# Two-layer gated transformer trunk with neighbourhood and grouped-query attention

A Trainium2 kernel in Tile, and a series of changes to it. Each change is traced through the code, then its result is given.

The kernel runs two layers over 768 tokens held feature-major, and most matrix products are built from float32r high and low parts on TensorE into PSUM. Weight chunks are consumed by `token_chunk` and `feat_chunk`, whose bodies go through `step`; after each body, `step` issues deferred closures, then attention work from `slots`, then modulation work from `side`. The two attention branches are timetables of small stages: scores, softmax on VectorE and ScalarE, TensorE transposes, the product with the values, and an evacuation into `oa` or `ob`. Most intermediates live in 24 single-buffer tags handed out by `galloc` and returned by `gfree`. Dependencies between engines are generated from tile accesses, so what the author controls is the order in which the code issues writes and reads.

## The inputs

The reference program's inputs, by name, type and shape:

~~~text
x_prompt: float32 [1, 512, 1024]
x_sample: float32 [1, 256, 1024]
c_prompt: float32 [1, 1024]
c_sample: float32 [1, 1024]
norm_g: float32 [2, 1024]
w_ada: float32 [2, 1024, 3072]
b_ada: float32 [2, 3072]
w_in: float32 [2, 1024, 5376]
b_gate: float32 [2, 2048]
rpb: float32 [2, 8, 15, 31]
q_norm_g: float32 [2, 64]
k_norm_g: float32 [2, 64]
w_pa: float32 [2, 512, 1024]
w_pb: float32 [2, 512, 1024]
w_out: float32 [2, 1024, 1024]
final_g: float32 [1024]
~~~

## The kernel

This version passes the check below. Parts that the changes do not touch are left out, as marked.

~~~python
from contextlib import ExitStack
import concourse.bass as bass
import concourse.tile as tile
from concourse import mybir
from concourse._compat import with_exitstack
F32 = mybir.dt.float32
F32R = mybir.dt.float32r
BF16 = mybir.dt.bfloat16
I32 = mybir.dt.int32
AF = mybir.ActivationFunctionType
ALU = mybir.AluOpType
AX = mybir.AxisListType
D = 1024
KC = 8
NP = 512
NS = 256
NT = NP + NS
DEPTH = 2
EPS = 1e-6
NGEN = 24
RPB_LEN = 1184
@with_exitstack
def trunk(ctx: ExitStack, tc: tile.TileContext, xT, wst, wad, vec, gain, trig, mask, eye, rpb, yT):
    nc = tc.nc
    A, V, G, T, S = nc.scalar, nc.vector, nc.gpsimd, nc.tensor, nc.sync
    const = ctx.enter_context(tc.tile_pool(name="const", bufs=1))
    hidp = ctx.enter_context(tc.tile_pool(name="hidp", bufs=1))
    wp = ctx.enter_context(tc.tile_pool(name="wp", bufs=2))
    vp = ctx.enter_context(tc.tile_pool(name="vp", bufs=2))
    genp = ctx.enter_context(tc.tile_pool(name="genp", bufs=1))
    ppool = ctx.enter_context(tc.tile_pool(name="ppool", bufs=4))
    ptp = ctx.enter_context(tc.tile_pool(name="ptp", bufs=2))
    up = ctx.enter_context(tc.tile_pool(name="up", bufs=1))
    bmp = ctx.enter_context(tc.tile_pool(name="bmp", bufs=2))
    smp = ctx.enter_context(tc.tile_pool(name="smp", bufs=6))
    drp = ctx.enter_context(tc.tile_pool(name="drp", bufs=1, space=bass.MemoryType.DRAM))
    ps_acc = ctx.enter_context(tc.tile_pool(name="ps_acc", bufs=3, space=bass.MemoryType.PSUM))
    ps_s = ctx.enter_context(tc.tile_pool(name="ps_s", bufs=2, space=bass.MemoryType.PSUM))
    ps_t = ctx.enter_context(tc.tile_pool(name="ps_t", bufs=2, space=bass.MemoryType.PSUM))
    ps_o = ctx.enter_context(tc.tile_pool(name="ps_o", bufs=1, space=bass.MemoryType.PSUM))
    ident = const.tile([128, 128], F32, name="ident")
    ones = const.tile([128, 128], F32, name="ones")
    masks = const.tile([128, 4, 256], BF16, name="masks")
    vecs = const.tile([128, 120], F32, name="vecs")
    cst = const.tile([128, 160], F32R, name="cst")
    csil = const.tile([128, 3, 16], F32, name="csil")
    ada_sc = const.tile([128, 8, 2], F32, name="ada_sc")
    ada_t = {}
    for l in range(DEPTH):
        for k in ("a", "shift", "gate"):
            ada_t[l, k] = const.tile([128, 8, 2], F32, name=f"ada_{k}{l}")
    bgh = const.tile([128, 32], F32, name="bgh")
    def v_c():
        return vecs[:, 0:16]
    def v_ng(l):
        return vecs[:, 16 + 8 * l:24 + 8 * l]
    def v_bada(l, s):
        o = 32 + 24 * l + 8 * s
        return vecs[:, o:o + 8]
    v_fg = vecs[:, 112:120]
    def pitch(ap):
        return ap.ap[0]
    def mm(out, lhsT, rhs, start, stop):
        T.matmul(out=out, lhsT=lhsT, rhs=rhs, start=start, stop=stop, skip_group_check=True)
    free = [f"g{i}" for i in range(NGEN)]
    owner = {}
    def galloc(shape, dtype, name):
        tag = free.pop(0)
        t = genp.tile(shape, dtype, tag=tag, name=name)
        owner[id(t)] = (tag, t)
        return t
    def gfree(t):
        tag, _ = owner.pop(id(t))
        free.append(tag)
# ... lines 75 to 81 left out
    srate = [0.5]
    def defer(k, fn):
        later.setdefault(step_no[0] + k, []).append(fn)
    def run_later():
        for fn in later.pop(step_no[0], []):
            fn()
    def slot_one():
        for fn in slots.pop(0):
            fn()
    def step(fn):
        fn()
        step_no[0] += 1
        run_later()
        if slots:
            credit[0] += rate[0]
            while credit[0] >= 1.0 and slots:
                credit[0] -= 1.0
                slot_one()
        else:
            credit[0] = 0.0
        if side:
            scredit[0] += srate[0]
            while scredit[0] >= 1.0 and side:
                scredit[0] -= 1.0
                side_one()
        else:
            scredit[0] = 0.0
    def side_one():
        for fn in side.pop(0):
            fn()
    def flush_later():
        while later:
            step_no[0] += 1
            run_later()
# ... lines 116 to 119 left out
    def w_load(upto):
        while loaded[0] < min(upto, n_half):
            i = loaded[0]
            r = wp.tile([128, 1024], F32, tag="raw", name="raw")
            S.dma_start(out=r, in_=wst[i])
            raws[i] = r
            loaded[0] += 1
# ... lines 127 to 129 left out
    def plan_chunk(name, nh):
        chunk_of[name] = (pos[0], nh)
        for k in range(nh):
            splits.append((name, k))
        pos[0] += nh
    done_split = [0]
    def split_one():
# ... lines 137 to 141 left out
        if k == 0:
            wts[name] = (
                wp.tile([128, 8, 256], F32R, tag="whi", name="whi"),
                wp.tile([128, 8, 256], F32R, tag="wlo", name="wlo"),
# ... lines 146 to 154 left out
    def need_split(name):
        a, n = chunk_of[name]
        while done_split[0] < a + n:
            split_one()
    def ahead(name, at):
        a, n = chunk_of[name]
        nxt = a + n
        if done_split[0] <= nxt + 1 and done_split[0] >= nxt and nxt < len(splits):
            nm = splits[nxt][0]
            nn = chunk_of[nm][1]
            if done_split[0] < nxt + nn:
                split_one()
    hid = {}
    def make_hid(l, xs):
        rb = rms_bc(xs)
        pend = []
        for k in range(KC):
            x = xs[k]
            hi = hidp.tile([128, NT], F32R, tag=f"hh{k}", name=f"hh{k}")
            lo = hidp.tile([128, NT], F32R, tag=f"hl{k}", name=f"hl{k}")
# ... lines 175 to 186 left out
    def hid_lo(l, k, t1, hi, lo):
        for g, (o, n) in enumerate(((0, NP), (NP, NS))):
            V.scalar_tensor_tensor(
                out=lo[:, o:o + n], in0=t1[:, o:o + n], scalar=ada_t[l, "shift"][:, k, g:g + 1],
                in1=hi[:, o:o + n].bitcast(F32), op0=ALU.add, op1=ALU.subtract)
        gfree(t1)
    sq_state = {}
    def sumsq_add(k, x):
        if k == 0:
            a = galloc([128, NT], F32, "ssq")
            sq_state["a"] = a
            A.activation(out=a, in_=x, func=AF.Square)
        else:
            q = galloc([128, NT], F32, "sq")
            A.activation(out=q, in_=x, func=AF.Square)
            V.tensor_add(out=sq_state["a"], in0=sq_state["a"], in1=q)
            gfree(q)
    def newton(x, n):
        y = smp.tile([128, n], F32, tag=f"ny{n}", name="ny", bufs=1)
        a = smp.tile([128, n], F32, tag=f"na{n}", name="na", bufs=1)
# ... lines 207 to 216 left out
    def filler(n):
        for _ in range(n):
            if fill:
                for fn in fill.pop(0):
                    fn()
    def rms_bc(xs):
        acc = sq_state.pop("a")
        filler(3)
        ps = ps_t.tile([128, 6], F32, tag="t", name="ssps")
# ... lines 226 to 228 left out
        ms = smp.tile([128, 6], F32, tag="ms", name="ms")
# ... lines 230 to 233 left out
        rb = [ps_s.tile([128, NP], F32, tag="s", name="rbp"), ps_s.tile([128, NS], F32, tag="s", name="rbs")]
# ... lines 235 to 263 left out
    def ada_rows(l, sec, i, acc, n):
        rows = smp.tile([4, 256], F32, tag="rows", name="rows", bufs=1)
        A.activation(out=rows[0:n, :], in_=acc[0:n, :], func=AF.Copy)
        return rows
    def ada_col(l, sec, i, rows, n):
        if i == 0:
            ada_cols[l, sec] = (const.tile([128, 8, 4], F32, tag="adacols", name="adacols", bufs=2), n)
        cols = ada_cols[l, sec][0]
        pt = ps_t.tile([128, 2, 4], F32, tag="t", name="adat")
# ... lines 273 to 277 left out
    def ada_slots(l, sec, split, alloc, free_, ahead_):
        out = [[] for _ in range(16 + ahead_ + 4)]
        raw = {}
        hl = {}
        cell = {}
        n = 4 if split else 2
        def load(k):
            raw[k] = alloc("raw", [128, 2, 256], F32)
            S.dma_start(out=raw[k], in_=wad[l, sec, k])
        def cut(k):
            h = alloc("hi", [128, 2, 256], F32R)
            lo = alloc("lo", [128, 2, 256], F32R)
            A.activation(out=h, in_=raw[k], func=AF.Copy)
            V.tensor_sub(out=lo, in0=raw[k], in1=h.bitcast(F32))
            free_(raw.pop(k))
            hl[k] = (h, lo)
        def mul(k):
            i, q = divmod(k, 4)
            if q == 0:
                cell[i] = ps_o.tile([128, 256], F32, tag="o", name="adap")
            acc = cell[i]
            for j in range(2):
                kc = 2 * q + j
                if split:
                    h, lo = hl[k]
                    mm(acc, cst[:, 4 * kc:4 * kc + 128], h[:, j, :], kc == 0, False)
                    mm(acc, cst[:, 4 * kc:4 * kc + 128], lo[:, j, :], False, kc == KC - 1)
                else:
                    mm(acc[0:2, :], csil[:, 2, 2 * kc:2 * kc + 2], raw[k][:, j, :], kc == 0, kc == KC - 1)
            if split:
                for t in hl.pop(k):
                    free_(t)
            else:
                free_(raw.pop(k))
        def rows_(i):
            cell[i, "r"] = ada_rows(l, sec, i, cell.pop(i), n)
        def col_(i):
            ada_col(l, sec, i, cell.pop((i, "r")), n)
        for k in range(16):
            out[k].append(lambda k=k: load(k))
# ... lines 318 to 324 left out
    def pool_alloc(kind, shape, dtype):
        if kind == "raw":
            return ppool.tile(shape, dtype, tag="p", name="adaraw")
        return ptp.tile(shape, dtype, tag="pth" if kind == "hi" else "ptl", name="adasplit")
    def gen_alloc(kind, shape, dtype):
        return galloc(shape, dtype, "ada" + kind)
    def token_chunk(name, evac, kouter=False):
        need_split(name)
        hi, lo = wts.pop(name)
        def mms(out, i, k, st):
            hh, hl = hid[k]
            sl = slice(128 * i, 128 * i + 128)
            mm(out, hh[:, sl], hi[:, k, :], st, False)
            mm(out, hh[:, sl], lo[:, k, :], False, False)
            mm(out, hl[:, sl], hi[:, k, :], False, k == KC - 1)
        if kouter:
            accs = [ps_acc.tile([128, 2, 256], F32, tag="acc", name="acct") for _ in range(3)]
            for k in range(KC):
                def f(k=k):
                    for i in range(6):
                        mms(accs[i // 2][:, i % 2, :], i, k, k == 0 and i % 2 == 0)
                        if k == KC - 1 and i % 2 == 1:
                            evac(i // 2, accs[i // 2])
                    if k in (2, 4):
                        ahead(name, k)
                step(f)
            return
        cur = {}
        for b in range(3):
            for j in range(4):
                def f(b=b, j=j):
                    if j == 0:
                        cur[b] = ps_acc.tile([128, 2, 256], F32, tag="acc", name="acct")
                    i = 2 * b + j // 2
                    for k in range(4 * (j % 2), 4 * (j % 2) + 4):
                        mms(cur[b][:, j // 2, :], i, k, k == 0 and j == 0)
                    if j == 3:
                        defer(2, lambda: evac(b, cur[b]))
                    if b == 0 and j == 2 or b == 1 and j == 1:
                        ahead(name, j)
                step(f)
    def feat_chunk(name, src, nk, evac, ksteps=2):
        need_split(name)
        hi, lo = wts.pop(name)
        cur = {}
        per = ksteps
        def mms(out, m, g, k, st):
            xh, xl = src[k]
            sl = slice(0, NP) if g == 0 else slice(NP, NT)
            ms = slice(128 * m, 128 * m + 128)
            mm(out, hi[:, k, ms], xh[:, sl], st, False)
            mm(out, hi[:, k, ms], xl[:, sl], False, False)
            mm(out, lo[:, k, ms], xh[:, sl], False, k == nk - 1)
        cnt = [0]
        for g in range(2):
            for m in range(2):
                kk = per * (1 + g)
                for k0 in range(0, nk, kk):
                    def f(g=g, m=m, k0=k0, kk=kk):
                        if k0 == 0:
                            if g == 0:
                                cur[m, 0] = ps_acc.tile([128, NP], F32, tag="acc", name="accp")
                            elif m == 0:
                                s_ = ps_acc.tile([128, 2, NS], F32, tag="acc", name="accs")
                                cur[0, 1] = s_[:, 0, :]
                                cur[1, 1] = s_[:, 1, :]
                        for k in range(k0, k0 + kk):
                            mms(cur[m, g], m, g, k, k == 0 and (g == 0 or m == 0))
                        if k0 + kk == nk:
                            if g == 0:
                                defer(2, lambda: evac(m, 0, cur[m, 0]))
                            elif m == 1:
                                defer(2, lambda: evac(0, 1, cur[0, 1]))
                                defer(2, lambda: evac(1, 1, cur[1, 1]))
                        cnt[0] += 1
                        if cnt[0] in (3, 6):
                            ahead(name, k0)
                    step(f)
    RNG = ((0, NP), (NP, NS))
    def evac_v(v4, b, acc):
# ... lines 405 to 413 left out
        V.tensor_sub(out=lo_o, in0=src, in1=hi_o.bitcast(F32))
    def evac_q(Q, hp, src, sl, fold=False, scale=0.125):
        p0 = 64 * hp
        p1 = 64 - p0
        if fold:
# ... lines 419 to 423 left out
        for s, a, b in pieces:
# ... lines 425 to 429 left out
            V.scalar_tensor_tensor(out=lo, in0=s, scalar=scale, in1=h.bitcast(F32), op0=ALU.mult, op1=ALU.subtract)
    def evac_k(Kh, Kl, hp, src, sl):
        p0 = 64 * hp
        p1 = 64 - p0
        h = Kh[p0:p0 + 64, sl]
        A.activation(out=h, in_=src[p0:p0 + 64], func=AF.Copy)
        A.activation(out=Kh[p1:p1 + 64, sl], in_=src[p0:p0 + 64], func=AF.Copy)
        V.tensor_sub(out=Kl[p0:p0 + 64, sl], in0=src[p0:p0 + 64], in1=h.bitcast(F32))
        V.tensor_sub(out=Kl[p1:p1 + 64, sl], in0=src[p0:p0 + 64], in1=h.bitcast(F32))
    def evac_o(dst, hp, op, o, n):
        p0 = 64 * hp
        p1 = 64 - p0
        tmp = smp.tile([128, NP], F32, tag="otmp", name="otmp", bufs=1)
        A.activation(out=tmp[p0:p0 + 64, 0:n], in_=op[p1:p1 + 64, 0:n], func=AF.Copy, scale=0.5)
        V.scalar_tensor_tensor(out=dst[p0:p0 + 64, o:o + n], in0=op[p0:p0 + 64, 0:n], scalar=0.5,
                               in1=tmp[p0:p0 + 64, 0:n], op0=ALU.mult, op1=ALU.add)
    def evac_pt(t):
        h = ptp.tile([128, 2, 256], F32R, tag="pth", name="pth")
        lo = ptp.tile([128, 2, 256], F32R, tag="ptl", name="ptl")
        A.activation(out=h, in_=t, func=AF.Copy)
        V.tensor_sub(out=lo, in0=t, in1=h.bitcast(F32))
        return h, lo
    def bm_build(l, h):
        U = up.tile([128, 1184], F32, tag="u", name="u")
# ... lines 454 to 456 left out
        bm = bmp.tile([128, 4, 256], F32, tag="bm", name="bm")
        pp = pitch(U)
        def pv(kc0, nk):
            return bass.AP(U.tensor, U.offset + 472 - 15 * kc0, [pp, [-15, nk], [-1, 8]])
        def sv(kk0, nk):
            return bass.AP(U.tensor, U.offset + 474 + 708 - 15 * kk0, [pp, [-15, nk], [-1, 4]])
        def add(o, mk, u, r):
            G.tensor_tensor(out=o.rearrange("p (c r) -> p c r", r=r), in0=u,
                            in1=mk.rearrange("p (c r) -> p c r", r=r), op=ALU.add)
# ... lines 466 to 473 left out
    def na_slots(l, h, base, Q, Kh, Kl, v4, dst, on_done, first):
        st = {}
        hp = h % 2
        hi4 = h % 4
        def at(k, fn):
            while len(slots_abs) <= base + k:
                slots_abs.append([])
            slots_abs[base + k].append(fn)
        def qk(i):
            if i >= 4:
                c = NP + 128 * (i - 4)
                return Q[:, c:c + 128], [K[:, NP:NT] for K in (Kh, Kl)]
            if i == 0:
                ks = [bass.AP(K.tensor, K.offset, [pitch(K), [384, 2], [1, 128]]) for K in (Kh, Kl)]
                return Q[:, 0:128], ks
            return Q[:, 128 * i:128 * i + 128], [K[:, 128 * (i - 1):128 * (i - 1) + 256] for K in (Kh, Kl)]
        def scores(u):
            sp = ps_s.tile([128, 2, 256], F32, tag="s", name="sp")
            for j in range(2):
                q, ks = qk(2 * u + j)
                mm(sp[:, j, :], q, ks[0], j == 0, False)
                mm(sp[:, j, :], q, ks[1], False, True)
            st["s", u] = sp
        def bias_max(u):
            sp = st.pop(("s", u))
            P = ppool.tile([128, 2, 256], F32, tag="p", name="p")
            ss = smp.tile([128, 8], F32, tag="ss", name="ss")
            bm = st["bm"]
            for j in range(2):
                bi = (1, 0, 0, 0, 2, 3)[2 * u + j]
                V.tensor_tensor_reduce(out=P[:, j, :], in0=sp[:, j, :], in1=bm[:, bi, :], scale=-1.0,
                                       scalar=3e38, op0=ALU.add, op1=ALU.min, accum_out=ss[:, j:j + 1])
            st["p", u] = (P, ss)
        def exps(u):
            P, ss = st["p", u]
            for j in range(2):
                A.activation(out=P[:, j, :], in_=P[:, j, :], func=AF.Exp, scale=-1.0,
                             bias=ss[:, j:j + 1], accum_out=ss[:, 2 + j:3 + j])
        def norm(u):
            P, ss = st["p", u]
            V.reciprocal(out=ss[:, 4:6], in_=ss[:, 2:4])
            for j in range(2):
                V.tensor_scalar(out=P[:, j, :], in0=P[:, j, :], scalar1=ss[:, 4 + j:5 + j], scalar2=None,
                                op0=ALU.mult)
        def p_of(i, b):
            return st["p", i // 2][0][:, i % 2, 128 * b:128 * b + 128]
        def trans(w):
            t = ps_t.tile([128, 2, 256], F32, tag="t", name="tp")
            if w == 2:
                for b in range(2):
                    for j in range(2):
                        T.transpose(t[:, b, 128 * j:128 * j + 128], p_of(4 + j, b), ident)
            else:
                for q in range(2):
                    blk = 2 * w + q
                    if blk in (0, 3):
                        src = p_of(0, 0 if blk == 0 else 1)
                        o = t[:, q, :]
                        T.transpose(bass.AP(o.tensor, o.offset, [pitch(o), [192, 2], [1, 64]]), src, ident)
                        T.transpose(t[:, q, 64:192], p_of(1 if blk == 0 else 3, 0 if blk == 0 else 1), ident)
                    else:
                        T.transpose(t[:, q, 0:128], p_of(blk, 1), ident)
                        T.transpose(t[:, q, 128:256], p_of(blk + 1, 0), ident)
            st["t", w] = t
        def ev(w):
            st["pt", w] = evac_pt(st.pop(("t", w)))
        def pv_p():
            o = ps_o.tile([128, NP], F32, tag="o", name="op")
            n = 0
            for blk in (0, 3, 1, 2):
                c = (0, 64, 192, 256)[blk]
                for pt in st["pt", blk // 2]:
                    mm(o[:, c:c + 256], v4[:, blk, hi4, :], pt[:, blk % 2, :], n == 0, n == 7)
                    n += 1
            st["o"] = o
        def pv_s():
            o = ps_o.tile([128, NP], F32, tag="o", name="os")
            n = 0
            for b in range(2):
                for pt in st["pt", 2]:
                    mm(o[:, 0:256], v4[:, 4 + b, hi4, :], pt[:, b, :], n == 0, n == 3)
                    n += 1
            st["o"] = o
        def pre():
            if first:
                st["bm"] = bm_build(l, h)
            else:
                st["bm"] = bms.pop((l, h))
            if h < 7:
                bms[l, h + 1] = bm_build(l, h + 1)
        at(0, pre)
        for u in range(3):
            at(u, lambda u=u: scores(u))
            at(u + 1, lambda u=u: bias_max(u))
            at(u + 2, lambda u=u: exps(u))
            at(u + 3, lambda u=u: norm(u))
        at(3, on_done)
        at(6, lambda: trans(0))
        at(7, lambda: ev(0))
        at(7, lambda: trans(1))
        at(8, lambda: ev(1))
        at(9, pv_p)
        at(9, lambda: trans(2))
        at(10, lambda: evac_o(dst, hp, st.pop("o"), 0, NP))
        at(10, lambda: ev(2))
        at(12, pv_s)
        at(13, lambda: evac_o(dst, hp, st.pop("o"), NP, NS))
    def gqa_slots(base, h, Q, Kh, Kl, vg, dst, on_done):
        st = {}
        hp = h % 2
        vi = 2 * (h // 4) + hp
        def at(k, fn):
            while len(slots_abs) <= base + k:
                slots_abs.append([])
            slots_abs[base + k].append(fn)
        def scores(i):
            sp = ps_s.tile([128, 512], F32, tag="s", name="gsp")
            if i < 4:
                q = Q[:, 128 * i:128 * i + 128]
                mm(sp, q, Kh[:, 0:NP], True, False)
                mm(sp, q, Kl[:, 0:NP], False, True)
            else:
                for j in range(2):
                    c = NP + 128 * j
                    mm(sp[:, 256 * j:256 * j + 256], Q[:, c:c + 128], Kh[:, NP:NT], j == 0, False)
                    mm(sp[:, 256 * j:256 * j + 256], Q[:, c:c + 128], Kl[:, NP:NT], False, True)
            st["s", i] = sp
        def rowmax(i):
            sp = st["s", i]
            ss = smp.tile([128, 8], F32, tag="ss", name="gss")
            if i < 4:
                V.tensor_reduce(out=ss[:, 0:1], in_=sp, axis=AX.X, op=ALU.max, negate=True)
            else:
                V.tensor_reduce(out=ss[:, 0:2], in_=sp.rearrange("p (a b) -> p a b", a=2), axis=AX.X,
                                op=ALU.max, negate=True)
            st["s", i] = (sp, ss)
        def exps(i):
            sp, ss = st["s", i]
            P = ppool.tile([128, 512], F32, tag="p", name="gp")
            if i < 4:
                A.activation(out=P, in_=sp, func=AF.Exp, bias=ss[:, 0:1], accum_out=ss[:, 2:3])
            else:
                for j in range(2):
                    A.activation(out=P[:, 256 * j:256 * j + 256], in_=sp[:, 256 * j:256 * j + 256], func=AF.Exp,
                                 bias=ss[:, j:j + 1], accum_out=ss[:, 2 + j:3 + j])
            st["p", i] = P
        def norm(i):
            _, ss = st.pop(("s", i))
            P = st["p", i]
            n = 1 if i < 4 else 2
            w = 512 // n
            V.reciprocal(out=ss[:, 4:4 + n], in_=ss[:, 2:2 + n])
            for j in range(n):
                V.tensor_scalar(out=P[:, w * j:w * j + w], in0=P[:, w * j:w * j + w],
                                scalar1=ss[:, 4 + j:5 + j], scalar2=None, op0=ALU.mult)
        def trans(half, w):
            t = ps_t.tile([128, 2, 256], F32, tag="t", name="gtp")
            for q in range(2):
                for j in range(2):
                    if half < 2:
                        b = 2 * w + q
                        src = st["p", 2 * half + j][:, 128 * b:128 * b + 128]
                    else:
                        src = st["p", 4][:, 256 * j + 128 * q:256 * j + 128 * q + 128]
                    T.transpose(t[:, q, 128 * j:128 * j + 128], src, ident)
            st["t", half, w] = t
        def ev(half, w):
            st["pt", half, w] = evac_pt(st.pop(("t", half, w)))
        def pv(half):
            o = ps_o.tile([128, NP], F32, tag="o", name="go")
            nb = 4 if half < 2 else 2
            n = 0
            for b in range(nb):
                for pt in st["pt", half, b // 2]:
                    mm(o[:, 0:256], vg[:, (b if half < 2 else 4 + b), vi, :], pt[:, b % 2, :], n == 0, n == 2 * nb - 1)
                    n += 1
            st["o", half] = o
        def ov(half):
            evac_o(dst, hp, st.pop(("o", half)), 256 * half, 256)
        for i, k in enumerate((0, 1, 2, 3, 8)):
            at(k, lambda i=i: scores(i))
            at(k + 1, lambda i=i: rowmax(i))
            at(k + 2, lambda i=i: exps(i))
            at(k + 3, lambda i=i: norm(i))
        at(10, on_done)
        at(6, lambda: trans(0, 0))
        at(7, lambda: ev(0, 0))
        at(7, lambda: trans(0, 1))
        at(8, lambda: ev(0, 1))
        at(9, lambda: pv(0))
        at(10, lambda: ov(0))
        at(9, lambda: trans(1, 0))
        at(10, lambda: ev(1, 0))
        at(10, lambda: trans(1, 1))
        at(11, lambda: ev(1, 1))
        at(13, lambda: pv(1))
        at(14, lambda: ov(1))
        at(13, lambda: trans(2, 0))
        at(14, lambda: ev(2, 0))
        at(16, lambda: pv(2))
        at(17, lambda: ov(2))
    bms = {}
    slots_abs = []
    def push_slots(upto=None):
        n = len(slots_abs) if upto is None else min(upto, len(slots_abs))
        while pushed[0] < n:
            slots.append(slots_abs[pushed[0]])
            pushed[0] += 1
# ... lines 682 to 698 left out
    def nxt(name):
        assert todo.pop(0) == name, name
    with tc.manual_schedule():
# ... lines 702 to 705 left out
        xs_tiles = [vp.tile([128, 4, NT], F32, tag="v", name="x0") for _ in range(2)]
# ... lines 707 to 736 left out
        for l in range(DEPTH):
# ... lines 738 to 743 left out
            def va(i, kouter):
                nxt(("va", l, i))
                cell = {}
                def evv(b, acc):
                    if not cell:
                        cell[0] = vp.tile([128, 6, 4, 128], F32R, tag="v", name="v4")
                    evac_v(cell[0], b, acc)
                token_chunk(("va", l, i), evv, kouter)
                v4s[i] = cell[0]
# ... lines 753 to 756 left out
            pushed[0] = 0
            slot_base = 0
            for p in range(4):
                nxt(("pair", l, p))
                Qs = [galloc([128, NT], F32R, "Q") for _ in range(2)]
                Khs = [galloc([128, NT], F32R, "Kh") for _ in range(2)]
                Kls = [galloc([128, NT], F32R, "Kl") for _ in range(2)]
                def evp(m, g, ps, Qs=Qs, Khs=Khs, Kls=Kls):
                    o, n = RNG[g]
                    for hp in range(2):
                        if m == 0:
                            evac_q(Qs[hp], hp, ps, slice(o, o + n), fold=g == 0)
                        else:
                            evac_k(Khs[hp], Kls[hp], hp, ps, slice(o, o + n))
                feat_chunk(("pair", l, p), hid, KC, evp)
                oa[p] = galloc([128, NT], F32, "oa")
                for hp in range(2):
                    h = 2 * p + hp
                    def dn(hp=hp, Qs=Qs, Khs=Khs, Kls=Kls):
                        gfree(Qs[hp])
                        gfree(Khs[hp])
                        gfree(Kls[hp])
                    na_slots(l, h, slot_base, Qs[hp], Khs[hp], Kls[hp], v4s[h // 4], oa[p], dn, h == 0)
                    slot_base += 8
                defer(3, lambda n=slot_base: push_slots(n))
            flush_later()
            push_slots()
            gn = galloc([128, 4, 64], F32, "gn")
            S.dma_start(out=gn, in_=gain[l].unsqueeze(0).to_broadcast([128, 4, 64]))
            tr = galloc([128, 6, 2, 64], F32, "tr")
# ... lines 787 to 796 left out
            GQ = [None] * 8
            GK = []
            def rope_evac(nh, tab, cell, b, acc):
                w = 64 * nh
                src = acc[:, :, 0:w].rearrange("p t (h d) -> p t h d", d=64)
                if not cell:
                    cell["r"] = [galloc([128, 3, 256], F32, "rr") for _ in range(2 if nh == 4 else 1)]
                    cell["ss"] = smp.tile([128, 6, nh], F32, tag=f"qss{nh}", name="qss", bufs=2)
                r, ss = cell["r"], cell["ss"]
                t1 = galloc([128, 2, nh, 64], F32, "rt1")
                t2 = galloc([128, 2, nh, 64], F32, "rt2")
# ... lines 808 to 824 left out
                gfree(sq)
            def rope_finish(nh, cell):
                r, ss = cell["r"], cell["ss"]
                V.tensor_scalar(out=ss, in0=ss, scalar1=1.0 / 64, scalar2=EPS, op0=ALU.mult, op1=ALU.add)
# ... lines 829 to 831 left out
                for i in range(6):
                    w = 64 * nh
                    dst = r[i // 3][:, i % 3, :] if nh == 4 else r[0][:, i // 2, w * (i % 2):w * (i % 2) + w]
                    dv = dst.rearrange("p (h d) -> p h d", d=64)
                    V.tensor_mul(out=dv, in0=dv, in1=yv[:, i, :].unsqueeze(2).to_broadcast([128, nh, 64]))
                    out.append(dst)
                return out
            def qb(i):
                nxt(("qb", l, i))
                cell = {}
                token_chunk(("qb", l, i), lambda b, acc: rope_evac(4, tabs[0], cell, b, acc))
                def fin():
                    cell["o"] = rope_finish(4, cell)
                def tr_(pr):
                    Qs = [galloc([128, NT], F32R, "GQ") for _ in range(2)]
                    o = cell["o"]
                    for g, (c, n) in enumerate(RNG):
                        t = ps_t.tile([128, n], F32, tag="t", name="qt")
                        for j in range(n // 128):
                            T.transpose(t[:, 128 * j:128 * j + 128], o[4 * g + j][:, 128 * pr:128 * pr + 128], ident)
                        for hp in range(2):
                            evac_q(Qs[hp], hp, t, slice(c, c + n))
                    for hp in range(2):
                        GQ[4 * i + 2 * pr + hp] = Qs[hp]
                    if pr == 1:
                        for t_ in cell["r"]:
                            gfree(t_)
                defer(3, fin)
                defer(5, lambda: tr_(0))
                defer(7, lambda: tr_(1))
            qb(0)
            qb(1)
            nxt(("kvb", l))
            cell = {}
            vg = vp.tile([128, 6, 4, 128], F32R, tag="v", name="vg")
            GK = []
            def kv_evac(b, acc):
                rope_evac(2, tabs[1], cell, b, acc)
                base = vg[:, 2 * b:2 * b + 2]
                pp = pitch(base)
# ... lines 872 to 877 left out
            token_chunk(("kvb", l), kv_evac)
            def kfin():
                cell["o"] = rope_finish(2, cell)
            def ktr():
                o = cell["o"]
                GK.extend([[galloc([128, NT], F32R, "GK") for _ in range(2)] for _ in range(2)])
                for g, (c, n) in enumerate(RNG):
                    t = ps_t.tile([128, n], F32, tag="t", name="kt")
                    for j in range(n // 128):
                        T.transpose(t[:, 128 * j:128 * j + 128], o[4 * g + j], ident)
                    for hp in range(2):
                        evac_k(GK[hp][0], GK[hp][1], hp, t, slice(c, c + n))
                for t_ in cell["r"]:
                    gfree(t_)
                for t_ in tabs:
                    gfree(t_)
            defer(3, kfin)
            defer(4, ktr)
            oaz = {}
            def zev(m, o, zt, chunk, ps, g):
                c, n = RNG[g]
                sl = slice(c, c + n)
                k = 2 * chunk + m
                src = o[k]
                if g == 0:
                    zt[m] = galloc([128, NT], F32, "zt")
                z = zt[m]
                A.activation(out=z[:, sl], in_=ps, func=AF.Tanh, scale=0.5)
                V.scalar_tensor_tensor(out=z[:, sl], in0=z[:, sl], scalar=1.0, in1=ps, op0=ALU.add, op1=ALU.mult)
                if g == 1:
                    def fin():
                        hi = galloc([128, NT], F32R, "zh")
                        lo = galloc([128, NT], F32R, "zl")
                        G.tensor_mul(out=z, in0=z, in1=src)
                        gfree(src)
                        o.pop(k)
                        A.activation(out=hi, in_=z, func=AF.Copy)
                        V.tensor_sub(out=lo, in0=z, in1=hi.bitcast(F32))
                        gfree(z)
                        oaz[k] = (hi, lo)
                    defer(1 + 2 * m, fin)
            def zchunk(kind, o, need):
                for i in range(2):
                    nxt((kind, l, i))
                    zt = {}
                    feat_chunk((kind, l, i), hid, KC, lambda m, g, ps, zt=zt, i=i: zev(m, o, zt, i, ps, g))
            while slots and len(slots_abs) - pushed[0] + len(slots) > 0 and slots:
                slot_one()
            zchunk("za", oa, None)
# ... lines 927 to 929 left out
            for h in range(8):
                if h % 2 == 0:
                    pr = h // 2
                    def alloc_ob(pr=pr):
                        ob[pr] = galloc([128, NT], F32, "ob")
# ... lines 935 to 937 left out
                def gdn(h=h):
                    gfree(GQ[h])
                    if h % 4 == 3:
                        gfree(GK[h // 4][0])
                        gfree(GK[h // 4][1])
                class Lazy:
                    def __init__(self, pr):
                        self.pr = pr
                    def __getitem__(self, ix):
                        return ob[self.pr][ix]
                gqa_slots(12 * h, h, GQ[h], GK[h // 4][0], GK[h // 4][1], vg, Lazy(h // 2), gdn)
            push_slots()
            mrg = {}
            merged = {}
            rate[0] = len(slots) / 60.0
            for br, (gk, pk) in enumerate((("ga", "pa"), ("gb", "pb"))):
                if br == 1:
                    while slots:
                        slot_one()
# ... lines 957 to 959 left out
                    if l + 1 < DEPTH:
                        for s_ in (1, 0):
                            side.extend(ada_slots(l + 1, s_, True, pool_alloc, lambda t: None, 3))
                        srate[0] = len(side) / 100.0
                for i in range(4):
                    nxt((gk, l, i))
                    ths = {}
                    def gev(m, g, ps, i=i, ths=ths):
                        c, n = RNG[g]
                        bc = 16 * l + 8 * br + 2 * i + m
                        if g == 0:
                            ths[m] = galloc([128, NT], F32, "th")
                        A.activation(out=ths[m][:, c:c + n], in_=ps, func=AF.Tanh, scale=0.5,
                                     bias=bgh[:, bc:bc + 1])
                    feat_chunk((gk, l, i), hid, KC, gev)
                    nxt((pk, l, i))
                    def yev(m, g, ps, i=i, ths=ths):
                        c, n = RNG[g]
                        k = 2 * i + m
                        t = ths[m]
                        V.scalar_tensor_tensor(out=t[:, c:c + n], in0=t[:, c:c + n], scalar=1.0, in1=ps,
                                               op0=ALU.add, op1=ALU.mult)
                        if g == 1:
                            if br == 0:
                                mrg[k] = t
                            else:
                                def fin():
                                    a = mrg.pop(k)
                                    G.tensor_add(out=t, in0=t, in1=a)
                                    gfree(a)
                                    if k >= 6:
                                        hi = hidp.tile([128, NT], F32R, tag=f"hh{k}", name="mh")
                                        lo = hidp.tile([128, NT], F32R, tag=f"hl{k}", name="ml")
                                    else:
                                        hi = galloc([128, NT], F32R, "mh")
                                        lo = galloc([128, NT], F32R, "ml")
                                    A.activation(out=hi, in_=t, func=AF.Copy)
                                    V.tensor_sub(out=lo, in0=t, in1=hi.bitcast(F32))
                                    gfree(t)
                                    merged[k] = (hi, lo)
                                defer(1 + m, fin)
                    feat_chunk((pk, l, i), oaz, 4, yev)
                flush_later()
                for hi, lo in oaz.values():
                    gfree(hi)
                    gfree(lo)
            xn_tiles = [vp.tile([128, 4, NT], F32, tag="v", name="xn") for _ in range(2)]
            xn = [xn_tiles[k // 4][:, k % 4, :] for k in range(KC)]
            xdn = drp.tile([D, NT], F32, name=f"xd{l}")
            xsrc = xT if l == 0 else xd
            res = {}
            def ld(k):
                if k < KC:
                    res[k] = galloc([128, NT], F32, "res")
                    S.dma_start(out=res[k], in_=xsrc[128 * k:128 * k + 128, :])
            ld(0)
            ld(1)
            for i in range(4):
                nxt(("wo", l, i))
                def wev(m, g, ps, i=i):
                    c, n = RNG[g]
                    k = 2 * i + m
                    V.scalar_tensor_tensor(out=xn[k][:, c:c + n], in0=ps, scalar=ada_t[l, "gate"][:, k, g:g + 1],
                                           in1=res[k][:, c:c + n], op0=ALU.mult, op1=ALU.add)
                    if g == 1:
                        gfree(res.pop(k))
                        sumsq_add(k, xn[k])
                        if l + 1 < DEPTH:
                            S.dma_start(out=xdn[128 * k:128 * k + 128, :], in_=xn[k])
                        ld(k + 2)
                feat_chunk(("wo", l, i), merged, KC, wev)
            flush_later()
            for k, (hi, lo) in merged.items():
                if k < 6:
                    gfree(hi)
# ... lines 1035 to 1043 left out
        rb = rms_bc(xs)
        for k in range(KC):
            y = galloc([128, NT], F32, "y")
            for g, (c, n) in enumerate(RNG):
# ... lines 1048 to 1051 left out
def _layout(inputs):
# ... lines 1053 to 1056 left out
    def to_T(x, rows):
        cols = x.shape[0] // rows
        return x.reshape(rows, cols, D).transpose(1, 0, 2).reshape(rows * cols, D).T
# ... lines 1060 to 1064 left out
    def halves(w):
        k = w.shape[0] // 512
        return [w[512 * i:512 * i + 512].reshape(4, 128, 256).transpose(1, 0, 2).reshape(128, 1024) for i in range(k)]
    def hperm(w):
        n = w.shape[1] // 64
        return w.reshape(w.shape[0], n, 64)[:, :, perm].reshape(w.shape[0], n * 64)
    def cols(w, sl, i, n=256):
        return w[:, sl][:, n * i:n * i + n]
# ... lines 1073 to 1096 left out
    def col(v):
        return v.reshape(-1, 128).T
# ... lines 1099 to 1115 left out
    NEG = -1e30
# ... lines 1117 to 1137 left out
_INS = ["xT", "wst", "wad", "vec", "gain", "trig", "mask", "eye", "rpb"]
def kernel(**inputs):
# ... lines 1140 to 1144 left out
    args = [
        nc.dram_tensor(f"in_{n}", arrays[n].shape, mybir.dt.from_np(arrays[n].dtype), kind="ExternalInput").ap()
        for n in _INS
    ]
    args.append(nc.dram_tensor("out_y", (D, NT), F32, kind="ExternalOutput").ap())
# ... lines 1150 to 1153 left out
    def back(t, rows):
        cols = t.shape[1] // rows
        return np.ascontiguousarray(t.T.reshape(cols, rows, D).transpose(1, 0, 2).reshape(1, rows * cols, D))
    return back(y[:, :NP], 8), back(y[:, NP:], 4)
~~~

## The check

Each version is built for the chip and then run in the instruction-level simulator with its race detector on. The run must end, and the outputs must be finite and agree with the reference within bounds. A version can fail by a data race (a PSUM bank conflict among them), a semaphore race, a deadlock, NaN or inf, wrong values, a read of memory that it has not written, or a refusal by the build. The simulator fills memory that was never written with NaN and refuses most reads of bytes that still belong to an earlier tile. Tile gives a tile its slot at its first write; tiles of one tag take their slots in the order in which the code first writes them, while other ready work may be reordered; a deadlock over slots is found when the kernel is built.

## Change 1, to the kernel above

~~~diff
--- before.py
+++ after.py
@@ -343,11 +343,11 @@
                 def f(k=k):
                     for i in range(6):
                         mms(accs[i // 2][:, i % 2, :], i, k, k == 0 and i % 2 == 0)
-                        if k == KC - 1 and i % 2 == 1:
-                            evac(i // 2, accs[i // 2])
                     if k in (2, 4):
                         ahead(name, k)
                 step(f)
+            for b in range(3):
+                evac(b, accs[b])
             return
         cur = {}
         for b in range(3):
~~~

The change takes the three `evac` calls of the `kouter` branch of `token_chunk` out of the last `k` step and issues them, in order, once all eight steps have run. Two things are to be checked: whether no work that `step` runs after the last matmuls needs a `ps_acc` slot still held by `accs`, and whether `v4` is first written in a place that its tag in `vp` allows.

`accs` takes all three slots of `ps_acc` (tag `acc`, `bufs=3`), and each [128, 2, 256] F32 tile fills the 2 KiB bank that the Trainium skill's PSUM page gives per partition. The call `step(f)` with `k` = 7 issues the last 18 matmuls, then `run_later()`, `slots` and `side`. The printed `ps_acc.tile` calls all stand in the two chunk functions. Attention stages allocate from `ps_s`, `ps_t` and `ps_o`, and `adap` comes from `ps_o`. The next `acc` tile belongs to the next chunk, which starts after `evac(2, accs[2])`. Nothing in between waits on a held slot, and each `evac` reads a finished sum.

`evv` creates `v4` in the call `evac(0, accs[0])`, which stands before `return`, so `v4s[i] = cell[0]` finds it. In tag `v`, `vg` follows in the `kvb` chunk and the `xn` tiles before `wo`. The older holders are the `xs` tiles; `make_hid` reads them to produce the `hid` that these matmuls consume. The first write of `v4` keeps its place in the tag and waits on no reader that needs `v4`.

Verdict: it passes the check.

Result: the version passed the check.

## Change 2, to the kernel above

~~~diff
--- before.py
+++ after.py
@@ -778,9 +778,7 @@
                         gfree(Kls[hp])
                     na_slots(l, h, slot_base, Qs[hp], Khs[hp], Kls[hp], v4s[h // 4], oa[p], dn, h == 0)
                     slot_base += 8
-                defer(3, lambda n=slot_base: push_slots(n))
-            flush_later()
-            push_slots()
+                push_slots(slot_base)
             gn = galloc([128, 4, 64], F32, "gn")
             S.dma_start(out=gn, in_=gain[l].unsqueeze(0).to_broadcast([128, 4, 64]))
             tr = galloc([128, 6, 2, 64], F32, "tr")
@@ -856,9 +854,9 @@
                     if pr == 1:
                         for t_ in cell["r"]:
                             gfree(t_)
-                defer(3, fin)
-                defer(5, lambda: tr_(0))
-                defer(7, lambda: tr_(1))
+                defer(2, fin)
+                defer(4, lambda: tr_(0))
+                defer(6, lambda: tr_(1))
             qb(0)
             qb(1)
             nxt(("kvb", l))
~~~

The change pushes each pair's slots as soon as they are registered, drops the deferred push, `flush_later()` and the closing `push_slots()`, and runs `fin` and `tr_` one step sooner. Two things are to be checked: whether `evp` has written `Qs`, `Khs` and `Kls` before `scores` reads them, and whether the entries of `slots_abs` past the last `slot_base` still reach `slots`.

`feat_chunk` files its last two evacuations with `defer(2, ...)`. `step` runs the body, raises `step_no`, calls `run_later()` and only then takes from `slots`, so these evacuations come at the end of the next step, ahead of its `slot_one()`. A pair's slots are pushed after its `feat_chunk` returns, so no `scores` of that pair is issued before `evp` has written `Qs`, `Khs` and `Kls`. That place holds.

`slot_base` ends at 8 x 8 = 64. Head 7 starts at 56 and reaches `at(13)`, so `slots_abs` has 70 lists. `push_slots(64)` stops when `pushed[0]` is 64. Lists 64 to 69 hold head 7's `ev(1)`, `pv_p`, `trans(2)`, `ev(2)`, `pv_s` and both `evac_o` calls. The `while slots` loop ahead of `zchunk("za", oa, None)` empties `slots` only, and the gqa heads then lay out their table from base 0.

Head 7 has `hp` = 1, so partitions 64 to 127 of `oa[3]` are never written. The pairs make 28 `galloc` calls on 24 tags, so `oa[3]` lies on a reused tag. `G.tensor_mul(out=z, in0=z, in1=src)` reads all 128 partitions and meets the earlier tile's bytes.

Verdict: it reads memory that it has not written, or goes out of bounds.

Result: the version read memory that it had not written, or went out of bounds.

~~~text
RuntimeError: Attempt to read data for sbuf tensor oa_1991 (id: 285) accessed memory that's potentially conflicting with
  - Q_876 (line 69, id: 145)
~~~

## Change 3, to the kernel above

~~~diff
--- before.py
+++ after.py
@@ -493,9 +493,6 @@
                 q, ks = qk(2 * u + j)
                 mm(sp[:, j, :], q, ks[0], j == 0, False)
                 mm(sp[:, j, :], q, ks[1], False, True)
-            st["s", u] = sp
-        def bias_max(u):
-            sp = st.pop(("s", u))
             P = ppool.tile([128, 2, 256], F32, tag="p", name="p")
             ss = smp.tile([128, 8], F32, tag="ss", name="ss")
             bm = st["bm"]
@@ -564,20 +561,19 @@
         at(0, pre)
         for u in range(3):
             at(u, lambda u=u: scores(u))
-            at(u + 1, lambda u=u: bias_max(u))
-            at(u + 2, lambda u=u: exps(u))
-            at(u + 3, lambda u=u: norm(u))
+            at(u + 1, lambda u=u: exps(u))
+            at(u + 2, lambda u=u: norm(u))
+        at(4, lambda: trans(0))
+        at(5, lambda: ev(0))
+        at(5, lambda: trans(1))
+        at(6, lambda: ev(1))
+        at(7, pv_p)
+        at(8, lambda: evac_o(dst, hp, st.pop("o"), 0, NP))
+        at(8, lambda: trans(2))
+        at(9, lambda: ev(2))
+        at(10, pv_s)
+        at(11, lambda: evac_o(dst, hp, st.pop("o"), NP, NS))
         at(3, on_done)
-        at(6, lambda: trans(0))
-        at(7, lambda: ev(0))
-        at(7, lambda: trans(1))
-        at(8, lambda: ev(1))
-        at(9, pv_p)
-        at(9, lambda: trans(2))
-        at(10, lambda: evac_o(dst, hp, st.pop("o"), 0, NP))
-        at(10, lambda: ev(2))
-        at(12, pv_s)
-        at(13, lambda: evac_o(dst, hp, st.pop("o"), NP, NS))
     def gqa_slots(base, h, Q, Kh, Kl, vg, dst, on_done):
         st = {}
         hp = h % 2
~~~

The change folds `bias_max` into `scores` in `na_slots`, and moves `exps`, `norm` and the transpose, `ev`, `pv` and `evac_o` stages to earlier slots. Two things are to be checked: whether every `trans` is issued after the `norm` of each `P` that it reads, and whether `ppool`, `ptp` and `ps_o` slots are released in time for the next first writes, across overlapping heads.

`scores(u)` stands in slot u, `exps(u)` in u + 1 and `norm(u)` in u + 2, so the norms are issued in slots 2, 3 and 4. `trans(0)` in slot 4 and `trans(1)` in slot 5 read blocks of u = 0 and u = 1, normalised by slot 3. `trans(2)` in slot 8 reads u = 2, normalised in slot 4. `pre` is the head's own first entry in slot 0, so `st["bm"]` exists for the folded reduction, and `on_done` in slot 3 follows `scores(2)` in slot 2.

Heads start 8 slots apart. Tag `p` has four slots and a head writes three tiles, in slots 0, 1 and 2, last read in 5, 5 and 8. Counted from a new head's slot 0, the tiles four places earlier were last read at -8, -3 and -3, before the writes at 0, 1 and 2.

`pth` and `ptl` have two slots each: written in 5, 6 and 9, read in 7, 7 and 10, next written in 13. The one `ps_o` slot is written in 7, emptied in 8, written in 10, emptied in 11, and next written in 15. Every first write finds a released slot.

Verdict: it passes the check.

Result: the version passed the check.

## Change 4, on top of change 1

~~~diff
--- before.py
+++ after.py
@@ -359,7 +359,7 @@
                     for k in range(4 * (j % 2), 4 * (j % 2) + 4):
                         mms(cur[b][:, j // 2, :], i, k, k == 0 and j == 0)
                     if j == 3:
-                        defer(2, lambda: evac(b, cur[b]))
+                        evac(b, cur[b])
                     if b == 0 and j == 2 or b == 1 and j == 1:
                         ahead(name, j)
                 step(f)
@@ -392,10 +392,10 @@
                             mms(cur[m, g], m, g, k, k == 0 and (g == 0 or m == 0))
                         if k0 + kk == nk:
                             if g == 0:
-                                defer(2, lambda: evac(m, 0, cur[m, 0]))
+                                evac(m, 0, cur[m, 0])
                             elif m == 1:
-                                defer(2, lambda: evac(0, 1, cur[0, 1]))
-                                defer(2, lambda: evac(1, 1, cur[1, 1]))
+                                evac(0, 1, cur[0, 1])
+                                evac(1, 1, cur[1, 1])
                         cnt[0] += 1
                         if cnt[0] in (3, 6):
                             ahead(name, k0)
@@ -588,22 +588,17 @@
             slots_abs[base + k].append(fn)
         def scores(i):
             sp = ps_s.tile([128, 512], F32, tag="s", name="gsp")
+            ss = smp.tile([128, 8], F32, tag="ss", name="gss")
             if i < 4:
                 q = Q[:, 128 * i:128 * i + 128]
                 mm(sp, q, Kh[:, 0:NP], True, False)
                 mm(sp, q, Kl[:, 0:NP], False, True)
+                V.tensor_reduce(out=ss[:, 0:1], in_=sp, axis=AX.X, op=ALU.max, negate=True)
             else:
                 for j in range(2):
                     c = NP + 128 * j
                     mm(sp[:, 256 * j:256 * j + 256], Q[:, c:c + 128], Kh[:, NP:NT], j == 0, False)
                     mm(sp[:, 256 * j:256 * j + 256], Q[:, c:c + 128], Kl[:, NP:NT], False, True)
-            st["s", i] = sp
-        def rowmax(i):
-            sp = st["s", i]
-            ss = smp.tile([128, 8], F32, tag="ss", name="gss")
-            if i < 4:
-                V.tensor_reduce(out=ss[:, 0:1], in_=sp, axis=AX.X, op=ALU.max, negate=True)
-            else:
                 V.tensor_reduce(out=ss[:, 0:2], in_=sp.rearrange("p (a b) -> p a b", a=2), axis=AX.X,
                                 op=ALU.max, negate=True)
             st["s", i] = (sp, ss)
@@ -652,26 +647,25 @@
             evac_o(dst, hp, st.pop(("o", half)), 256 * half, 256)
         for i, k in enumerate((0, 1, 2, 3, 8)):
             at(k, lambda i=i: scores(i))
-            at(k + 1, lambda i=i: rowmax(i))
-            at(k + 2, lambda i=i: exps(i))
-            at(k + 3, lambda i=i: norm(i))
-        at(10, on_done)
-        at(6, lambda: trans(0, 0))
-        at(7, lambda: ev(0, 0))
-        at(7, lambda: trans(0, 1))
-        at(8, lambda: ev(0, 1))
-        at(9, lambda: pv(0))
-        at(10, lambda: ov(0))
-        at(9, lambda: trans(1, 0))
-        at(10, lambda: ev(1, 0))
-        at(10, lambda: trans(1, 1))
-        at(11, lambda: ev(1, 1))
-        at(13, lambda: pv(1))
-        at(14, lambda: ov(1))
-        at(13, lambda: trans(2, 0))
-        at(14, lambda: ev(2, 0))
-        at(16, lambda: pv(2))
-        at(17, lambda: ov(2))
+            at(k + 1, lambda i=i: exps(i))
+            at(k + 2, lambda i=i: norm(i))
+        at(4, lambda: trans(0, 0))
+        at(5, lambda: ev(0, 0))
+        at(5, lambda: trans(0, 1))
+        at(6, lambda: ev(0, 1))
+        at(7, lambda: pv(0))
+        at(8, lambda: ov(0))
+        at(8, lambda: trans(1, 0))
+        at(9, lambda: ev(1, 0))
+        at(9, lambda: trans(1, 1))
+        at(10, lambda: ev(1, 1))
+        at(11, lambda: pv(1))
+        at(12, lambda: ov(1))
+        at(12, lambda: trans(2, 0))
+        at(13, lambda: ev(2, 0))
+        at(14, lambda: pv(2))
+        at(15, lambda: ov(2))
+        at(9, on_done)
     bms = {}
     slots_abs = []
     def push_slots(upto=None):
@@ -780,7 +774,6 @@
                     slot_base += 8
                 defer(3, lambda n=slot_base: push_slots(n))
             flush_later()
-            push_slots()
             gn = galloc([128, 4, 64], F32, "gn")
             S.dma_start(out=gn, in_=gain[l].unsqueeze(0).to_broadcast([128, 4, 64]))
             tr = galloc([128, 6, 2, 64], F32, "tr")
@@ -891,8 +884,9 @@
                     gfree(t_)
                 for t_ in tabs:
                     gfree(t_)
-            defer(3, kfin)
-            defer(4, ktr)
+            defer(1, kfin)
+            defer(2, ktr)
+            push_slots()
             oaz = {}
             def zev(m, o, zt, chunk, ps, g):
                 c, n = RNG[g]
@@ -920,7 +914,8 @@
                 for i in range(2):
                     nxt((kind, l, i))
                     zt = {}
-                    feat_chunk((kind, l, i), hid, KC, lambda m, g, ps, zt=zt, i=i: zev(m, o, zt, i, ps, g))
+                    feat_chunk((kind, l, i), hid, KC, lambda m, g, ps: zev(m, o, zt, i, ps, g))
+                flush_later()
             while slots and len(slots_abs) - pushed[0] + len(slots) > 0 and slots:
                 slot_one()
             zchunk("za", oa, None)
~~~

The change calls `evac` inside the finishing step, folds `rowmax` into `scores` with an earlier `gqa_slots` timetable, moves the closing `push_slots()` behind the `kvb` chunk, and flushes in `zchunk`. Two things are to be checked: whether the late-pushed `na_slots` tail holds no slot that intervening work needs, and whether each retimed `gqa_slots` stage follows the stage whose tile it reads.

The deferred pushes bring 64 lists into `slots`; lists 64 to 69, head 7's `at(8)` to `at(13)`, arrive with the `push_slots()` behind `kvb`. After list 63 the tail keeps one of two `ps_t` tiles (from `trans(1)`), one of two `pth`/`ptl` pairs, one of four `P` tiles, and `v4s[1]`. `ps_o` is empty, since head 6's last `evac_o` is in list 61. In between, `tr_` empties each `qt` through `evac_q` right after its transposes, so one `ps_t` slot is enough. `vg` takes the `vp` slot of `v4s[0]`, last read in list 36. The `while slots` loop issues the tail before `za` reads `oa[3]`.

In `gqa_slots`, `scores` now ends with the reduction into `ss`, in slots 0, 1, 2, 3 and 8, and the norms fall in 2, 3, 4, 5 and 10. The transposes of halves 0, 1 and 2 start in 4, 8 and 12. Their last `ev` calls are in 6, 10 and 13, `pv` in 7, 11 and 14, `ov` in 8, 12 and 15. `on_done` in 9 follows `scores(4)`.

`zev` now runs inside its own step, so the lambda sees the right `zt` and `i`.

Verdict: it passes the check.

Result: the version passed the check.

## Change 5, on top of change 4

~~~diff
--- before.py
+++ after.py
@@ -493,9 +493,6 @@
                 q, ks = qk(2 * u + j)
                 mm(sp[:, j, :], q, ks[0], j == 0, False)
                 mm(sp[:, j, :], q, ks[1], False, True)
-            st["s", u] = sp
-        def bias_max(u):
-            sp = st.pop(("s", u))
             P = ppool.tile([128, 2, 256], F32, tag="p", name="p")
             ss = smp.tile([128, 8], F32, tag="ss", name="ss")
             bm = st["bm"]
@@ -564,20 +561,19 @@
         at(0, pre)
         for u in range(3):
             at(u, lambda u=u: scores(u))
-            at(u + 1, lambda u=u: bias_max(u))
-            at(u + 2, lambda u=u: exps(u))
-            at(u + 3, lambda u=u: norm(u))
+            at(u + 1, lambda u=u: exps(u))
+            at(u + 2, lambda u=u: norm(u))
+        at(4, lambda: trans(0))
+        at(5, lambda: ev(0))
+        at(5, lambda: trans(1))
+        at(6, lambda: ev(1))
+        at(7, pv_p)
+        at(8, lambda: evac_o(dst, hp, st.pop("o"), 0, NP))
+        at(8, lambda: trans(2))
+        at(9, lambda: ev(2))
+        at(10, pv_s)
+        at(11, lambda: evac_o(dst, hp, st.pop("o"), NP, NS))
         at(3, on_done)
-        at(6, lambda: trans(0))
-        at(7, lambda: ev(0))
-        at(7, lambda: trans(1))
-        at(8, lambda: ev(1))
-        at(9, pv_p)
-        at(9, lambda: trans(2))
-        at(10, lambda: evac_o(dst, hp, st.pop("o"), 0, NP))
-        at(10, lambda: ev(2))
-        at(12, pv_s)
-        at(13, lambda: evac_o(dst, hp, st.pop("o"), NP, NS))
     def gqa_slots(base, h, Q, Kh, Kl, vg, dst, on_done):
         st = {}
         hp = h % 2
@@ -774,6 +770,7 @@
                     slot_base += 8
                 defer(3, lambda n=slot_base: push_slots(n))
             flush_later()
+            push_slots()
             gn = galloc([128, 4, 64], F32, "gn")
             S.dma_start(out=gn, in_=gain[l].unsqueeze(0).to_broadcast([128, 4, 64]))
             tr = galloc([128, 6, 2, 64], F32, "tr")
@@ -959,7 +956,7 @@
                 for i in range(4):
                     nxt((gk, l, i))
                     ths = {}
-                    def gev(m, g, ps, i=i, ths=ths):
+                    def gev(m, g, ps):
                         c, n = RNG[g]
                         bc = 16 * l + 8 * br + 2 * i + m
                         if g == 0:
@@ -968,7 +965,7 @@
                                      bias=bgh[:, bc:bc + 1])
                     feat_chunk((gk, l, i), hid, KC, gev)
                     nxt((pk, l, i))
-                    def yev(m, g, ps, i=i, ths=ths):
+                    def yev(m, g, ps):
                         c, n = RNG[g]
                         k = 2 * i + m
                         t = ths[m]
@@ -994,7 +991,8 @@
                                     merged[k] = (hi, lo)
                                 defer(1 + m, fin)
                     feat_chunk((pk, l, i), oaz, 4, yev)
-                flush_later()
+                if br == 1:
+                    flush_later()
                 for hi, lo in oaz.values():
                     gfree(hi)
                     gfree(lo)
@@ -1011,7 +1009,7 @@
             ld(1)
             for i in range(4):
                 nxt(("wo", l, i))
-                def wev(m, g, ps, i=i):
+                def wev(m, g, ps):
                     c, n = RNG[g]
                     k = 2 * i + m
                     V.scalar_tensor_tensor(out=xn[k][:, c:c + n], in0=ps, scalar=ada_t[l, "gate"][:, k, g:g + 1],
@@ -1023,7 +1021,6 @@
                             S.dma_start(out=xdn[128 * k:128 * k + 128, :], in_=xn[k])
                         ld(k + 2)
                 feat_chunk(("wo", l, i), merged, KC, wev)
-            flush_later()
             for k, (hi, lo) in merged.items():
                 if k < 6:
                     gfree(hi)
~~~

The change folds `bias_max` into `scores` on an earlier `na_slots` timetable, restores `push_slots()` after the pairs, drops default arguments, and narrows or removes two `flush_later()` calls. Two things are to be checked: whether each `o` tile in `ps_o` is evacuated before the next one must be written, and whether `gev`, `yev` and `wev` run while `i` and `ths` still belong to their chunk.

In `na_slots`, `pv_p` writes `op` in slot 7 and `evac_o` empties it in 8; `pv_s` writes in 10 and is emptied in 11; the next head, 8 slots on, writes in 15. The transposes in 4, 5 and 8 follow the norms in 2, 3 and 4. With the restored `push_slots()` all 56 + 12 = 68 lists reach `slots`, and they are issued before `za`, so list 67 empties the last `o` tile before a gqa `pv`. There `pv` stands in 7, 11 and 14, `ov` in 8, 12 and 15, and the next head writes in 19. In branch 1 `slots` is drained before `side` receives its `adap` work. The one `ps_o` slot is therefore back each time.

In the version it starts from, `feat_chunk` calls `evac` inside the body that `step(f)` executes at once. `gev`, `yev` and `wev` have all been called when `feat_chunk` returns, before `i` advances or `ths` is rebound. `fin` keeps `k` and `t` of its own `yev` call, and the flush under `br == 1` completes `merged`. Branch 0 and `wev` defer nothing, and `zchunk` flushes its own closures, so the removed flushes had nothing left to run.

Verdict: it passes the check.

Result: the version passed the check.
